# A change to a kernel

A Trainium2 kernel in Tile for eight cores. Each change is traced through the code before it is run; then its result is given, and at the end why.

## The inputs

From the reference program:

~~~python
D_MODEL = 1024
BATCH = 1
SEQ = 256
DEPTH = 2
CHUNK = 64
Q_BLOCK = 128
ROPE_THETA = 10000.0
RMS_EPS = 1e-6
D_FF = 2816
DA_HEADS = 4
DA_HEAD_DIM = 64
DA_V_DIM = 2 * DA_HEAD_DIM
DA_WIDTH = DA_HEADS * DA_V_DIM
ML_HEADS = 4
ML_QK_DIM = 64
ML_V_DIM = 128
ML_WIDTH = ML_HEADS * ML_V_DIM
ML_CONV = 4
ML_QK_COLS = 2 * ML_HEADS * ML_QK_DIM
MIX_WIDTH = DA_WIDTH + ML_WIDTH
COLS = (DA_HEADS * 2 * DA_HEAD_DIM, DA_HEADS * 2 * DA_HEAD_DIM, DA_WIDTH,
        ML_QK_COLS, ML_WIDTH, ML_WIDTH, 2 * ML_HEADS)
SPLIT_IDX = tuple(int(s) for s in np.cumsum(COLS)[:-1])
IN_COLS = int(sum(COLS))
kernel_name = 'hybrid_diffattn_mlstm_macaron'
_drawn_inputs = setup_float32
def setup_float32(seed: int = 0) -> dict:
    key = jax.random.key(0)
    ks = jax.random.split(key, 13)
    f32 = jnp.float32
    x = jax.random.normal(ks[0], (BATCH, SEQ, D_MODEL), f32)
    ffn_w_in = jax.random.normal(ks[1], (DEPTH, 2, D_MODEL, 2 * D_FF), f32) * D_MODEL ** -0.5
    ffn_w_out = jax.random.normal(ks[2], (DEPTH, 2, D_FF, D_MODEL), f32) * D_FF ** -0.5
    norm_gains = 1.0 + 0.05 * jax.random.normal(ks[3], (DEPTH, 6, D_MODEL), f32)
    mix_w_in = jax.random.normal(ks[4], (DEPTH, D_MODEL, IN_COLS), f32) * D_MODEL ** -0.5
    mix_w_out = jax.random.normal(ks[5], (DEPTH, MIX_WIDTH, D_MODEL), f32) * MIX_WIDTH ** -0.5
    da_lambda = 0.1 * jax.random.normal(ks[6], (DEPTH, 4, DA_HEAD_DIM), f32)
    da_subln_g = 1.0 + 0.05 * jax.random.normal(ks[7], (DEPTH, DA_V_DIM), f32)
    ml_conv_w = jax.random.normal(ks[8], (DEPTH, ML_CONV, ML_QK_COLS), f32) * ML_CONV ** -0.5
    ml_conv_b = 0.01 * jax.random.normal(ks[9], (DEPTH, ML_QK_COLS), f32)
    ml_gate_b = jnp.concatenate([
        0.1 * jax.random.normal(ks[10], (DEPTH, ML_HEADS), f32),
        jax.random.uniform(ks[11], (DEPTH, ML_HEADS), f32, minval=3.0, maxval=6.0)], axis=-1)
    ml_norm_g = 1.0 + 0.05 * jax.random.normal(ks[12], (DEPTH, ML_V_DIM), f32)
    return {'x': x, 'ffn_w_in': ffn_w_in, 'ffn_w_out': ffn_w_out, 'norm_gains': norm_gains,
            'mix_w_in': mix_w_in, 'mix_w_out': mix_w_out, 'da_lambda': da_lambda,
            'da_subln_g': da_subln_g, 'ml_conv_w': ml_conv_w, 'ml_conv_b': ml_conv_b,
            'ml_gate_b': ml_gate_b, 'ml_norm_g': ml_norm_g}
def setup_float32(seed=0):
    import zlib
    import numpy as np
    out = dict(_drawn_inputs(seed))
    spreads = {}
    factors = {'ml_conv_b': 7.249}
    for name, (base, spread) in spreads.items():
        noise = np.random.default_rng([zlib.crc32(name.encode()), seed]).standard_normal(out[name].shape)
        drawn = base * np.exp(spread * noise) if base else spread * noise
        out[name] = __import__('jax').numpy.asarray(drawn.astype(out[name].dtype))
    for name, factor in factors.items():
        out[name] = (out[name] * factor).astype(out[name].dtype)
    return out
def setup_inputs():
    return {k: jnp.asarray(v).astype(jnp.bfloat16) for k, v in setup_float32(0).items()}
~~~

## The kernel

This version passes the check below.

~~~python
import math
import ml_dtypes
import numpy as np
import concourse.bass as bass
from concourse import mybir
BF = mybir.dt.bfloat16
F32 = mybir.dt.float32
AF = mybir.ActivationFunctionType
OP = mybir.AluOpType
AX = mybir.AxisListType
GROUPS = [list(range(8))]
NEG = -1e30
EPS = 1e-6
D, FF, SH = 1024, 2816, 352
HID = [(0, 128), (128, 128), (256, 96)]
class Driver:
    HOP = 120
    def __init__(self, filler):
        self.filler = filler
        self.log = []
        self.free, self.events, self.threads, self.n = {}, {}, [], 0
    def add(self, gen, ready=0, prio=0):
        self.n += 1
        t = dict(gen=gen, ready=ready, prio=prio, n=self.n, op=None, val=None)
        self.threads.append(t)
        self._next(t)
    def _next(self, t):
        while True:
            try:
                op = t["gen"].send(None)
            except StopIteration:
                self.threads.remove(t)
                return
            if op[0] == "T":
                t["ready"] += op[1]
            elif op[0] == "at":
                t["ready"] = max(t["ready"], op[1])
            elif op[0] == "set":
                self.events[op[1]] = t["ready"]
            elif op[0] == "go":
                self.add(op[1], t["ready"], t["prio"] + op[2])
            else:
                t["op"] = op
                return
    def run(self):
        while self.threads:
            best = None
            for t in self.threads:
                op = t["op"]
                if op[0] == "wait":
                    if op[1] not in self.events:
                        continue
                    key = (max(t["ready"], self.events[op[1]]), -1, 0, t["n"])
                else:
                    key = (max(t["ready"], self.free.get(op[0], 0)), op[2] if len(op) > 2 else t["prio"], t["ready"], t["n"])
                if best is None or key < best[0]:
                    best = (key, t)
            assert best is not None, "threads wait for each other"
            t, op = best[1], best[1]["op"]
            start = best[0][0]
            if op[0] == "wait":
                t["ready"] = start
            else:
                gap = start - self.free.get(op[0], 600)
                if op[0] == "P" and gap > 250:
                    self.filler(int(gap / 107))
                self.free[op[0]] = start + op[1]
                if op[0] == "X":
                    self.log.append(start)
                t["ready"] = start + op[1] + self.HOP
            self._next(t)
def input_shard_spec():
    return {}
def _tables():
    bf = ml_dtypes.bfloat16
    p = np.arange(128)
    ident = np.eye(128, dtype=np.float32)
    mean = np.full((128, 128), 1.0 / 1024, np.float32)
    causal = np.where(p[:, None] <= p[None, :], 0.0, NEG).astype(np.float32)
    one = np.ones((128, 128), np.float32)
    rot = np.zeros((128, 128), np.float32)
    rot[p ^ 32, p] = 1.0
    cb = np.concatenate([ident, mean, causal, one, rot], 1).astype(bf)
    inv = 10000.0 ** (-np.arange(0, 64, 2, dtype=np.float32) / 64)
    ang = np.arange(256, dtype=np.float32)[None, :] * inv[:, None].astype(np.float32)
    c, s = np.cos(ang), np.sin(ang)
    cos = np.concatenate([c, c], 0)
    sin = np.concatenate([-s, s], 0)
    rope = np.stack([np.concatenate([cos * 0.125, cos], 0), np.concatenate([sin * 0.125, sin], 0)], 1)
    km = np.zeros((64, 2, 256), np.float32)
    for st in range(2):
        km[st, 0, st * 128:st * 128 + 64] = 1.0
        km[st, 1, st * 128 + 64:st * 128 + 128] = NEG
    sel = np.zeros((8, 2), np.float32)
    sel[:4, 0] = 1.0
    sel[4:, 1] = -1.0
    return cb, rope.astype(np.float32), km.astype(bf), sel
def kernel(tc, ins, outs):
    nc = tc.nc
    x, out = ins["x"], outs[0]
    cb_np, rope_np, km_np, sel_np = _tables()
    cb_d = nc.inline_tensor(cb_np, "tab_cb")
    rope_d = nc.inline_tensor(rope_np, "tab_rope")
    km_d = nc.inline_tensor(km_np, "tab_km")
    sel_d = nc.inline_tensor(sel_np, "tab_sel")
    pid = nc.sync.partition_id()
    head, mp = pid % 4, pid // 4
    gpid = nc.gpsimd.partition_id()
    ghead = gpid % 4
    with (
        tc.sbuf_pool(name="keep", bufs=1) as keep,
        tc.sbuf_pool(name="ffw", bufs=2) as ffw,
        tc.sbuf_pool(name="work", bufs=2) as work,
        tc.sbuf_pool(name="one", bufs=1) as one,
        tc.psum_pool(name="ps", bufs=7) as psp,
        tc.psum_pool(name="fill", bufs=1) as fillp,
        tc.manual_schedule(engines={mybir.EngineType.PE, mybir.EngineType.Activation, mybir.EngineType.DVE,
                                    mybir.EngineType.Pool}),
    ):
        cnt = [0]
        def K(shape, dt, name):
            return keep.tile(shape, dt, name=name)
        def W(shape, dt, tag):
            cnt[0] += 1
            return work.tile(shape, dt, name=f"{tag}_{cnt[0]}", tag=tag)
        def W1(shape, dt, tag):
            cnt[0] += 1
            return one.tile(shape, dt, name=f"{tag}_{cnt[0]}", tag=tag)
        def P(s, shape, dt=F32):
            cnt[0] += 1
            return psp.tile(shape, dt, name=f"ps{s}_{cnt[0]}", tag="ps")
        zero = keep.tile([128, 128], BF, name="zero")
        nc.vector.memset(zero[:], 0.0)
        idle = fillp.tile([128, 512], F32, name="idle")
        def filler(n):
            for _ in range(n):
                nc.tensor.matmul(idle[:, 0:128], lhsT=zero[:], rhs=zero[:], start=True, stop=True)
        V, S, G, T = nc.vector, nc.scalar, nc.gpsimd, nc.tensor
        gdma = nc.gpsimd.dma_start
        issued = []
        def dma(out, in_, window=720):
            kb = math.prod(out.shape) * (4 if out.dtype == F32 else 2) / 1024
            if out.shape[-1] < 256:
                kb *= 2
            ins = nc.sync.dma_start(out=out, in_=in_).ins
            tot = kb
            for prev, size in reversed(issued):
                tot += size
                if tot > window:
                    tc.add_manual_dep(ins, prev.name, mybir.DependencyInfo(
                        mybir.DependencyClass.Sync, mybir.DependencyReason.DATA), reason="loads in flight")
                    break
            issued.append((ins, kb))
        epsc = K([128, 2], F32, "epsc")
        V.memset(epsc[:, 0:1], EPS)
        V.memset(epsc[:, 1:2], math.log(EPS))
        nc.scalar.preload_act_table_set("natural_log_exp_and_others")
        xs = [K([128, D], BF, f"xs{s}") for s in range(2)]
        xo = K([32, D], BF, "xo")
        cb = K([128, 640], BF, "cb")
        dma(xs[0][:], x[0, 0:128, :], 4000)
        nc.scalar.dma_start(out=cb[:], in_=cb_d[:, :])
        gr = K([100, 128], BF, "gr")
        nc.scalar.dma_start(out=gr[0:96, :], in_=ins["norm_gains"].rearrange("l i (k d) -> (l i k) d", d=128))
        gdma(out=gr[96:98, :], in_=ins["da_subln_g"][:, :])
        gdma(out=gr[98:100, :], in_=ins["ml_norm_g"][:, :])
        ident, mean, causal, oneb, rot = (cb[:, i * 128:(i + 1) * 128] for i in range(5))
        wg, wu, wo, wt, wn, wmo = {}, {}, {}, {}, {}, {}
        def load_ffn_in(l, f, part=range(4), window=720):
            for h in part:
                for nm, dst, off in (("g", wg, 0), ("u", wu, FF)):
                    t = ffw.tile([128, 2, SH], BF, name=f"w{nm}{l}{f}{h}", tag=f"w{nm}{h}")
                    dst[l, f, h] = t
                    src = ins["ffn_w_in"][l, f, h * 256:(h + 1) * 256, bass.ds(pid * SH + off, SH)]
                    dma(t[:], src.rearrange("(k p) c -> p k c", p=128), window)
        def load_ffn_out(l, f, window=720):
            for i, (o, n) in enumerate(HID):
                t = ffw.tile([128, D], BF, name=f"wo{l}{f}{i}", tag=f"wo{i}")
                wo[l, f, i] = t
                dma(t[0:n, :], ins["ffn_w_out"][l, f, bass.ds(pid * SH + o, n), :], window)
        def load_mix_in(l):
            w = ins["mix_w_in"][l]
            t = K([128, 8, 256], BF, f"wt{l}")
            n = K([128, 8, 384], BF, f"wn{l}")
            wt[l], wn[l] = t, n
            def ld(dst, c0, width, parts):
                m = 8 // parts
                for i in range(parts):
                    dma(dst[:, i * m:(i + 1) * m, :],
                        w[i * m * 128:(i + 1) * m * 128, bass.ds(c0, width)].rearrange("(k p) c -> p k c", p=128))
            ld(t[:, :, 128:192], head * 64 + 1536, 64, 1)
            ld(t[:, :, 192:256], head * 64 + 1792, 64, 1)
            ld(t[:, :, 0:64], head * 128 + mp * 64, 64, 1)
            ld(t[:, :, 64:128], head * 128 + mp * 64 + 512, 64, 1)
            ld(n[:, :, 0:128], head * 128 + 1024, 128, 2)
            ld(n[:, :, 128:256], head * 128 + 2048, 128, 2)
            ld(n[:, :, 256:384], head * 128 + 2560, 128, 2)
        def load_mix_out(l):
            for k in (4, 5, 6, 7, 0, 1, 2, 3):
                t = K([128, D], BF, f"wm{l}{k}")
                wmo[l, k] = t
                dma(t[:], ins["mix_w_out"][l, k * 128:(k + 1) * 128, :])
        load_ffn_in(0, 0, (0, 1), 4000)
        dma(xs[1][:], x[0, 128:256, :], 4000)
        load_ffn_in(0, 0, (2, 3), 4000)
        load_ffn_out(0, 0, 4000)
        for s in range(2):
            dma(xo[s * 16:(s + 1) * 16, :], x[0, bass.ds(pid * 16 + s * 128, 16), :], 4000)
        rope = K([128, 2, 256], F32, "rope")
        selc = K([128, 2], F32, "selc")
        gdma(out=selc[:], in_=sel_d[bass.ds(gpid, 1), :].partition_broadcast(128))
        lamb, cwt, cbr, gbx, wgx, qx, kx = [], [], [], [], [], [], []
        onef = K([1, 128], F32, "onef")
        V.memset(onef[:], 1.0)
        ulhs = K([1, 256], F32, "ulhs")
        def small_loads(l, put, hd):
            wgx.append(K([128, 8, 33], BF, f"wgx{l}"))
            gbx.append(K([1, 33], BF, f"gbx{l}"))
            V.memset(wgx[l][:], 0.0)
            V.memset(gbx[l][:], 0.0)
            for g, c in ((0, 32), (1, 0)):
                put(out=wgx[l][:, :, c:c + 1],
                    in_=ins["mix_w_in"][l][:, bass.ds(hd + 3072 + g * 4, 1)].rearrange("(k p) c -> p k c", p=128))
                put(out=gbx[l][:, c:c + 1], in_=ins["ml_gate_b"][l:l + 1, bass.ds(hd + g * 4, 1)])
            a, b = K([128, 256], BF, f"qx{l}"), K([128, 256], BF, f"kx{l}")
            put(out=a[64:128, :], in_=km_d[:, 0, :])
            put(out=b[64:128, :], in_=km_d[:, 1, :])
            qx.append(a)
            kx.append(b)
            t = K([128, 4], BF, f"cw{l}")
            for g in range(2):
                put(out=t[g * 64:(g + 1) * 64, :],
                    in_=ins["ml_conv_w"][l, :, bass.ds(hd * 64 + g * 256, 64)].rearrange("j c -> c j"))
            cwt.append(t)
            t = K([1, 2, 64], BF, f"cbr{l}")
            for g in range(2):
                put(out=t[:, g, :], in_=ins["ml_conv_b"][l:l + 1, bass.ds(hd * 64 + g * 256, 64)])
            cbr.append(t)
            t = K([128, 4, 64], BF, f"lam{l}")
            put(out=t[:], in_=ins["da_lambda"][l:l + 1].partition_broadcast(128))
            lamb.append(t)
        small_loads(0, gdma, ghead)
        small_loads(1, gdma, ghead)
        load_mix_in(0)
        dma(rope[:], rope_d[:, :, :])
        load_mix_out(0)
        load_ffn_in(0, 1)
        load_ffn_out(0, 1)
        load_ffn_in(1, 0)
        load_ffn_out(1, 0)
        load_mix_in(1)
        load_mix_out(1)
        load_ffn_in(1, 1)
        load_ffn_out(1, 1)
        MM = 64
        gT = K([128, 100], F32, "gT")
        gH = K([128, 96], F32, "gH")
        res = [None, None]
        flip = [0, 0]
        def gain(l, i, t=gT):
            c = (l * 6 + i) * 8
            return t[:, c:c + 8]
        def bc(g, n):
            return g.unsqueeze(2).broadcast_to([128, 8, n])
        def r16(ap):
            return ap.rearrange("p (r t) -> p r t", t=16)
        def k16(ap):
            return ap.rearrange("p (k t) -> p k t", t=16)
        def rsqrt(src, shape, scale, tag):
            ln = W(shape, F32, tag + "l")
            yield "A", 100
            S.activation(ln[:], src, AF.Ln, scale=scale, bias=epsc[:, 0:1])
            r = W(shape, F32, tag + "r")
            yield "A", 100
            S.activation(r[:], ln[:], AF.Exp, scale=-0.5)
            return r
        def start_consts():
            yield "P", 200
            gp = P(0, [128, 100], BF)
            T.transpose(gp[:], gr[:], ident[0:100, 0:100])
            yield "D", 150
            V.tensor_copy(gT[:], gp[:])
            yield "D", 150
            V.tensor_scalar(gH[:], gT[:, 0:96], 0.5, None, OP.mult)
            yield ("set", "gains")
        def warm_up():
            yield ("at", 6500)
            yield "P", 0
        def own_residual():
            yield ("at", 13500)
            yield "P", 300
            op = P(1, [128, 8, 32], BF)
            for k in range(8):
                T.transpose(op[:, k, :], xo[:, k * 128:(k + 1) * 128], ident[0:32, 0:32])
            for s in range(2):
                t = W([128, 8, 16], F32, f"res{s}")
                yield "D", 200
                V.tensor_copy(t[:], op[:, :, s * 16:(s + 1) * 16])
                res[s] = t
        def first_norm(s):
            sq = W1([128, D], BF, f"part{s}")
            ss = W([128, 1], F32, "fss")
            yield "A", 1050
            S.activation(sq[:], xs[s][:], AF.Square, accum_out=ss[:])
            r = yield from rsqrt(ss[:], [128, 1], 1.0 / 1024, f"f{s}")
            xn = W([128, D], BF, f"rv{s}")
            yield "D", 600
            V.tensor_scalar(xn[:], xs[s][:], r[:], None, OP.mult)
            h = W([128, 8, 8, 16], BF, f"hT{s}")
            g = gain(0, 0)
            yield ("wait", "gains")
            for q in range(2):
                yield "P", 450
                tp = P(s, [128, 4, 128], BF)
                for k in range(4):
                    T.transpose(tp[:, k, :], xn[:, (q * 4 + k) * 128:(q * 4 + k + 1) * 128], ident)
                yield "D", 600
                V.tensor_tensor(h[:, :, q * 4:q * 4 + 4, :].rearrange("p r k t -> p k r t"),
                                tp[:].rearrange("p k (r t) -> p k r t", t=16),
                                g[:, q * 4:q * 4 + 4].unsqueeze(2).unsqueeze(3).broadcast_to([128, 4, 8, 16]), OP.mult)
            return h
        def exchange(dst, src, s, ns, **pat):
            yield "T", 380
            yield "X", ns
            with tc.collective(replica_groups=GROUPS, shared_outs=[dst], sems=1, stream=f"st{s}") as cc:
                (recv,) = cc.sems
                inc = cc.remote_dma_broadcast_einops(dst, src, remote_sem=recv, **pat)
                cc.wait_inc(recv, inc, acquire=[dst])
            yield "T", 100
        def mm4(n):
            return n * MM
        def ffn(l, f, s, h):
            hid = []
            if (l, f, s) == (0, 0, 0):
                gus = [[P(s, [128, 128]) for _ in range(2)] for _ in HID]
                for q in range(4):
                    for i, (o, n) in enumerate(HID):
                        yield "P", 4 * MM
                        for j, wsrc in enumerate((wg, wu)):
                            for k in range(q * 2, q * 2 + 2):
                                T.matmul(r16(gus[i][j][0:n, :]), lhsT=wsrc[l, f, q][:, k % 2, o:o + n], rhs=h[:, :, k, :],
                                         start=k == 0, stop=k == 7)
                        if q == 3:
                            hd = W([128, 128], BF, f"hd{s}{i}")
                            hid.append(hd)
                            yield ("go", silu_mul(gus[i][0][:], gus[i][1][:], hd, n, (l, f, s, i)), -1)
            for i, (o, n) in enumerate(() if hid else HID):
                gu = P(s, [128, 2, 128])
                for j, wsrc in enumerate((wg, wu)):
                    for kk in range(2):
                        yield "P", 4 * MM
                        for k in range(kk * 4, kk * 4 + 4):
                            T.matmul(r16(gu[0:n, j, :]), lhsT=wsrc[l, f, k // 2][:, k % 2, o:o + n], rhs=h[:, :, k, :],
                                     start=k == 0, stop=k == 7)
                hd = W([128, 128], BF, f"hd{s}{i}")
                hid.append(hd)
                yield ("go", silu_mul(gu[:, 0, :], gu[:, 1, :], hd, n, (l, f, s, i)), -1)
            part = W1([128, 8, 8, 16], BF, f"part{s}")
            dps = [P(s, [128, 4, 128]) for _ in range(2)]
            for i, (o, n) in enumerate(HID):
                yield ("wait", (l, f, s, i))
                for q in range(2):
                    yield "P", 4 * MM, -3 + s
                    for dd in range(4):
                        d = q * 4 + dd
                        T.matmul(dps[q][:, dd, :], lhsT=wo[l, f, i][0:n, d * 128:(d + 1) * 128], rhs=hid[i][0:n, :],
                                 start=i == 0 and dd == 0, stop=i == 2 and dd == 3)
                    if i == 2:
                        yield ("go", evac(part, dps[q], q * 2, (l, f, s, "e", q * 2)), -1)
                        yield ("go", evac(part, dps[q], q * 2 + 1, (l, f, s, "e", q * 2 + 1)), -1)
            for q in range(4):
                yield ("wait", (l, f, s, "e", q))
            rv = W([128, 8, 128], BF, f"rv{s}")
            yield from exchange(rv[:], part[:].rearrange("p s k t -> p s (k t)"), s, 728, rearrange="R p S f -> S p R f")
            H = P(s, [128, 128])
            for rr in range(2):
                yield "P", 4 * MM, -4
                for r in range(rr * 4, rr * 4 + 4):
                    T.matmul(H[:], lhsT=ident, rhs=rv[:, r, :], start=r == 0, stop=r == 7)
            return H
        def gate_up(gate, up, pr, n, ev):
            yield "D", 200
            V.tensor_copy(pr[0:n, :], up[0:n, :])
            yield "D", 200
            V.tensor_tensor(pr[0:n, :], gate[0:n, :], pr[0:n, :], OP.mult)
        def silu_mul(gate, up, hd, n, ev):
            s, i = ev[2], ev[3]
            e = W([128, 128], F32, f"se{s}")
            pr = W([128, 128], F32, f"sg{s}")
            yield ("go", gate_up(gate, up, pr, n, ev), 0)
            yield "A", 160
            S.activation(e[0:n, :], gate[0:n, :], AF.Exp, scale=-1.0)
            yield "A", 180
            S.activation(e[0:n, :], e[0:n, :], AF.Ln, bias=1.0)
            yield "A", 180
            S.activation(e[0:n, :], e[0:n, :], AF.Exp, scale=-1.0)
            yield "D", 200
            V.tensor_tensor(hd[0:n, :], e[0:n, :], pr[0:n, :], OP.mult)
            yield ("set", ev)
        def evac(part, dp, q, ev):
            o_ap = part[:, :, q * 2:q * 2 + 2, :].rearrange("p s k t -> p k s t")
            i_ap = dp[:, q % 2 * 2:q % 2 * 2 + 2, :].rearrange("p k (s t) -> p k s t", t=16)
            if q % 2 == 0:
                yield "A", 270
                S.activation(o_ap, i_ap, AF.Copy)
            else:
                yield "D", 340
                V.tensor_copy(o_ap, i_ap)
            yield ("set", ev)
        def colstat(s, sq, n=16):
            yield "P", 230, -4
            ms = idle[:, 128 + s * 64 + flip[s] * 32:128 + s * 64 + flip[s] * 32 + n]
            flip[s] ^= 1
            for k in range(8):
                T.matmul(ms, lhsT=mean, rhs=sq[:, k, :], start=k == 0, stop=k == 7)
            return ms
        def hg_of(H, hg, g):
            yield "D", 200
            V.tensor_tensor(hg[:], k16(H[:]), bc(g, 16), OP.mult)
        def post(l, s, H, gi, half, nxt):
            sq = W([128, 8, 16], BF, f"psq{s}")
            yield "A", 160
            S.activation(sq[:], k16(H[:]), AF.Square)
            hg = W([128, 8, 16], F32, f"hg{s}")
            yield ("go", hg_of(H, hg, gain(l, gi, gH if half else gT)), 0)
            ms = yield from colstat(s, sq)
            rs = yield from rsqrt(ms, [128, 16], 1.0, f"n{s}")
            t = W([128, 8, 16], F32, f"pt{s}")
            yield "D", 200
            V.tensor_tensor(t[:], hg[:], rs[:].unsqueeze(1).broadcast_to([128, 8, 16]), OP.mult)
            if nxt is None:
                fo = W([128, 16, 8], BF, f"fo{s}")
                yield "D", 200
                V.tensor_tensor(fo[:].rearrange("p t k -> p k t"), t[:], res[s][:], OP.add)
                return fo
            r = W([128, 8, 16], F32, f"res{s}")
            yield "D", 200
            V.tensor_tensor(r[:], t[:], res[s][:], OP.add)
            res[s] = r
            sq2 = W([128, 8, 16], BF, f"psq2{s}")
            yield "A", 160
            S.activation(sq2[:], r[:], AF.Square)
            xg = W([128, 8, 16], F32, f"xg{s}")
            yield ("go", xg_of(r, xg, gain(*nxt)), 0)
            ms2 = yield from colstat(s, sq2)
            rs2 = yield from rsqrt(ms2, [128, 16], 1.0, f"n{s}")
            hn = W([128, 8, 16], BF, f"hn{s}")
            yield "D", 200
            V.tensor_tensor(hn[:], xg[:], rs2[:].unsqueeze(1).broadcast_to([128, 8, 16]), OP.mult)
            h = W([128, 8, 8, 16], BF, f"hT{s}")
            yield from exchange(h[:].rearrange("p r k t -> p r (k t)"), hn[:].rearrange("p k t -> p (k t)"), s, 728,
                                repeat="R p f -> S p R f")
            return h
        def xg_of(r, xg, g):
            yield "D", 200
            V.tensor_tensor(xg[:], r[:], bc(g, 16), OP.mult)
        mc = {}
        def mix_consts(l, at):
            yield ("at", at)
            yield ("wait", "gains")
            if l:
                yield ("wait", "rep1")
            lam_init = 0.8 - 0.6 * math.exp(-0.3 * l)
            pr = W([128, 2, 64], F32, "lpr")
            yield "D", 200
            V.tensor_tensor(pr[:], lamb[l][:, 0:4:2, :], lamb[l][:, 1:4:2, :], OP.mult)
            sm = W([128, 2], F32, "lsm")
            yield "D", 200
            V.tensor_reduce(sm[:], pr[:], AX.X, OP.add)
            ex = W([128, 2], F32, "lex")
            yield "A", 100
            S.activation(ex[:], sm[:], AF.Exp)
            lam = W([128, 1], F32, "llam")
            yield "D", 100
            V.tensor_tensor(lam[:], ex[:, 0:1], ex[:, 1:2], OP.subtract)
            coef = K([128, 1], F32, f"coef{l}")
            yield "D", 100
            V.tensor_scalar(lam[:], lam[:], lam_init, selc[:, 1:2], OP.add, OP.mult)
            yield "D", 100
            V.tensor_tensor(coef[:], lam[:], selc[:, 0:1], OP.add)
            cwf = K([128, 4], F32, f"cwf{l}")
            yield "D", 100
            V.tensor_copy(cwf[:], cwt[l][:])
            dj = K([128, 4, 128], BF, f"dj{l}")
            for j in range(4):
                yield "D", 130
                V.tensor_scalar(dj[:, j, :], ident, cwf[:, j:j + 1], None, OP.mult)
            gs = K([128, 1], F32, f"gs{l}")
            yield "D", 100
            V.tensor_scalar(gs[:], gT[:, 96 + l:97 + l], 1.0 - lam_init, None, OP.mult)
            xc = K([128, 3 + 256], BF, f"xc{l}")
            yield "D", 100
            V.memset(xc[:, 0:3], 0.0)
            mc[l] = dict(
                coef=coef, dj=dj, gs=gs, xc=xc, mqk=K([64, 2, 256], BF, f"mqk{l}"), mlg=gT[:, 98 + l:99 + l],
                v=K([128, 2, 256], BF, f"vv{l}"), sc=K([1, 2, 256], F32, f"scan{l}"), uc={},
            )
            yield ("set", ("mc", l))
        def mix_gate(l, s, h, ev, out):
            c = mc[l]
            tk = slice(s * 128, (s + 1) * 128)
            gp = P(s, [33, 128])
            for kk in range(2):
                yield "P", 4 * MM
                for k in range(kk * 4, kk * 4 + 4):
                    T.matmul(r16(gp[:]), lhsT=wgx[l][:, k, :], rhs=h[:, :, k, :], start=k == 0, stop=False)
            T.matmul(gp[:], lhsT=gbx[l][:], rhs=oneb[0:1, :], start=False, stop=True)
            a = W([1, 128], F32, "ga")
            yield "A", 160
            S.activation(a[:], gp[0:1, :], AF.Abs)
            ig = W([1, 128], F32, "gi")
            yield "D", 200
            V.tensor_copy(ig[:], gp[32:33, :])
            e = W([1, 128], F32, "ge")
            yield "A", 160
            S.activation(e[:], a[:], AF.Exp, scale=-1.0)
            ln = W([1, 128], F32, "gl")
            yield "A", 160
            S.activation(ln[:], e[:], AF.Ln, bias=1.0)
            lf = W([1, 128], F32, "gf")
            yield "D", 200
            V.scalar_tensor_tensor(lf[:], gp[0:1, :], 0.0, ln[:], OP.min, OP.subtract)
            sc = c["sc"]
            b0 = 0.0 if s == 0 else sc[:, 0, 127:128]
            m0 = 0.0 if s == 0 else sc[:, 1, 127:128]
            if s:
                yield ("wait", (l, 0, "scan"))
            yield "D", 350
            V.tensor_tensor_scan(sc[:, 0, tk], onef[0:1, :], lf[:], b0, OP.mult, OP.add)
            yield "D", 350
            V.tensor_tensor_scan(sc[:, 1, tk], lf[:], ig[:], m0, OP.add, OP.max)
            yield ("set", ev + ("scan",))
            yield "D", 200
            V.tensor_tensor(ulhs[0:1, tk], ig[:], sc[:, 0, tk], OP.subtract)
            nM = W([1, 128], F32, "nM")
            yield "D", 200
            V.tensor_tensor(nM[:], sc[:, 0, tk], sc[:, 1, tk], OP.subtract)
            yield ("go", mix_ucol(l, s, ev, sc[:, 1, tk], out), 0)
            yield "P", (2 * s + 1) * 270 + 70, -2
            ub = P(s, [128, s + 1, 128])
            for j in range(s + 1):
                T.matmul(ub[:, j, :], lhsT=onef[0:1, :], rhs=nM[:], start=True, stop=j < s)
            T.matmul(ub[:, s, :], lhsT=ident, rhs=causal, start=False, stop=True)
            ee = W([128, s + 1, 128], F32, f"ee{s}")
            yield ("wait", ev + ("uc",))
            yield ("wait", (l, 0, "uc"))
            for j in range(s + 1):
                yield "A", 180
                S.activation(ee[:, j, :], ub[:, j, :], AF.Exp, bias=c["uc"][j][:])
            out["ee"] = ee
            yield ("set", ev + ("ee",))
        def mix_ucol(l, s, ev, m, out):
            c = mc[l]
            yield "P", 80, -2
            up = idle[:, 384 + s:385 + s]
            T.matmul(up, lhsT=ulhs[:, s * 128:(s + 1) * 128], rhs=onef[0:1, 0:1], start=True, stop=True)
            uc = W([128, 1], F32, f"uc{s}")
            yield "A", 100
            S.activation(uc[:], up, AF.Copy)
            c["uc"][s] = uc
            yield ("set", ev + ("uc",))
            fr = W([1, 128], BF, "fr")
            yield "A", 160
            S.activation(fr[:], m, AF.Exp, scale=-2.0, bias=epsc[0:1, 1:2])
            yield "P", MM
            fl = P(s, [128, 128])
            T.matmul(fl[:], lhsT=oneb[0:1, :], rhs=fr[:], start=True, stop=True)
            out["fl"] = fl
            yield ("set", ev + ("fl",))
        def mix_o(l, s, h, ev, out):
            c = mc[l]
            hk = W1([128, 8, 128], BF, f"part{s}")
            yield "D", 340
            V.tensor_copy(hk[:].rearrange("p k (r t) -> p r k t", t=16), h[:])
            n1 = P(s, [128, 256])
            for kk in range(4):
                yield "P", 4 * MM, 2 + 4 * s
                for k in range(kk * 2, kk * 2 + 2):
                    T.matmul(n1[:], lhsT=hk[:, k, :], rhs=wn[l][:, k, 0:256], start=k == 0, stop=k == 7)
            yield "A", 270
            S.activation(c["v"][:, s, :], n1[:], AF.Copy)
            yield ("set", ev + ("v",))
            mo = P(s, [128, 128])
            for kk in range(2):
                yield "P", 4 * MM, 2 + 4 * s
                for k in range(kk * 4, kk * 4 + 4):
                    T.matmul(r16(mo[:]), lhsT=wn[l][:, k, 256:384], rhs=h[:, :, k, :], start=k == 0, stop=k == 7)
            so = W([128, 128], F32, "so")
            yield "A", 160
            S.activation(so[:], mo[:], AF.Exp, scale=-1.0)
            yield "A", 160
            S.activation(so[:], so[:], AF.Ln, bias=1.0)
            sg = W([128, 128], F32, "sg")
            yield "A", 160
            S.activation(sg[:], so[:], AF.Exp, scale=-1.0)
            out["sg"] = sg
            yield ("set", ev + ("sg",))
        def mix_ml(l, s, h, ev, out, snd):
            c = mc[l]
            nb = s + 1
            tk = slice(s * 128, (s + 1) * 128)
            p3 = P(s, [128, 128])
            for kk in range(2):
                yield "P", 4 * MM
                for k in range(kk * 4, kk * 4 + 4):
                    T.matmul(r16(p3[:]), lhsT=wt[l][:, k, 128:256], rhs=h[:, :, k, :], start=k == 0, stop=k == 7)
            xc = c["xc"]
            yield "A", 160
            S.activation(xc[:, 3 + s * 128:3 + (s + 1) * 128], p3[:], AF.Copy)
            yield ("set", ev + ("xc",))
            yield ("wait", (l, 0, "xc"))
            cv = P(s, [64, 2, 128])
            yield "P", 10 * MM
            for g in range(2):
                for j in range(4):
                    T.matmul(cv[:, g, :], lhsT=c["dj"][:, j, g * 64:(g + 1) * 64], rhs=xc[:, s * 128 + j:s * 128 + j + 128],
                             start=j == 0, stop=False)
                T.matmul(cv[:, g, :], lhsT=cbr[l][0:1, g, :], rhs=oneb[0:1, :], start=False, stop=True)
            ce = W([64, 2, 128], F32, "ce")
            yield "A", 270
            S.activation(ce[:], cv[:], AF.Exp, scale=-1.0)
            yield "A", 270
            S.activation(ce[:], ce[:], AF.Ln, bias=1.0)
            cr = W([64, 2, 128], F32, "cr")
            yield "A", 270
            S.activation(cr[:], ce[:], AF.Exp, scale=-1.0)
            mqk = c["mqk"]
            yield "D", 340
            V.tensor_tensor(mqk[:, :, tk], cr[:], cv[:], OP.mult)
            yield ("set", ev + ("mqk",))
            yield ("wait", (l, 0, "mqk"))
            yield "P", nb * MM
            sm = P(s, [128, nb, 128])
            for j in range(nb):
                T.matmul(sm[:, j, :], lhsT=mqk[:, 1, j * 128:(j + 1) * 128], rhs=mqk[:, 0, tk], start=True, stop=True)
            yield ("wait", ev + ("ee",))
            ww = W([128, nb, 128], BF, f"ww{s}")
            yield "D", 200 * nb
            V.scalar_tensor_tensor(ww[:], sm[:], 0.125, out["ee"][:], OP.mult, OP.mult)
            yield ("wait", ev + ("v",))
            yield ("wait", (l, 0, "v"))
            yield "P", 2 * nb * MM
            nd = P(s, [128, 2, 128])
            for j in range(nb):
                T.matmul(nd[:, 0, :], lhsT=c["v"][:, j, 128:256], rhs=ww[:, j, :], start=j == 0, stop=j == s)
            for j in range(nb):
                T.matmul(nd[:, 1, :], lhsT=oneb, rhs=ww[:, j, :], start=j == 0, stop=j == s)
            sq = W([128, 128], BF, "zsq")
            yield "A", 160
            S.activation(sq[:], nd[:, 0, :], AF.Square)
            d2 = W([128, 128], F32, "zd2")
            yield "A", 160
            S.activation(d2[:], nd[:, 1, :], AF.Square)
            yield ("wait", ev + ("fl",))
            yield ("wait", ev + ("sg",))
            yield "P", MM
            ms = P(s, [128, 128])
            T.matmul(ms[:], lhsT=mean, rhs=sq[:], start=True, stop=True)
            yield "D", 200
            V.scalar_tensor_tensor(d2[:], d2[:], EPS, out["fl"][:], OP.mult, OP.max)
            yield "D", 200
            V.scalar_tensor_tensor(d2[:], ms[:], 8.0, d2[:], OP.mult, OP.add)
            yield "A", 160
            S.activation(d2[:], d2[:], AF.Ln)
            za = W([128, 128], F32, "za")
            yield "D", 200
            V.scalar_tensor_tensor(za[:], nd[:, 0, :], c["mlg"], out["sg"][:], OP.mult, OP.mult)
            yield "A", 160
            S.activation(d2[:], d2[:], AF.Exp, scale=-0.5)
            yield "D", 200
            V.tensor_tensor(snd[:, :, 1, :], r16(za[:]), r16(d2[:]), OP.mult)
            yield ("set", ev + ("ml",))
        def rope_cos(t1, p1, tk):
            yield "D", 200
            V.tensor_tensor(t1[:], p1[:], rope[:, 0, tk], OP.mult)
        def mix_da(l, s, h, ev, snd):
            c = mc[l]
            nb = s + 1
            nk = nb * 128
            tk = slice(s * 128, (s + 1) * 128)
            p1 = P(s, [128, 128])
            for kk in range(2):
                yield "P", 4 * MM
                for k in range(kk * 4, kk * 4 + 4):
                    T.matmul(r16(p1[:]), lhsT=wt[l][:, k, 0:128], rhs=h[:, :, k, :], start=k == 0, stop=k == 7)
            pb = W([128, 128], BF, f"pb{s}")
            yield "A", 160
            S.activation(pb[:], p1[:], AF.Copy)
            t1 = W([128, 128], F32, "rt1")
            yield ("go", rope_cos(t1, p1, tk), 0)
            yield "P", MM
            p2 = P(s, [128, 128])
            T.matmul(p2[:], lhsT=rot, rhs=pb[:], start=True, stop=True)
            t2 = W([128, 128], F32, "rt2")
            yield "D", 200
            V.tensor_tensor(t2[:], p2[:], rope[:, 1, tk], OP.mult)
            yield "D", 200
            V.tensor_tensor(qx[l][0:64, tk], t1[0:64, :], t2[0:64, :], OP.add)
            yield "D", 200
            V.tensor_tensor(kx[l][0:64, tk], t1[64:128, :], t2[64:128, :], OP.add)
            yield ("set", ev + ("kx",))
            yield ("wait", (l, 0, "kx"))
            yield "P", nb * MM
            sd = P(s, [128, nk])
            T.matmul(sd[:], lhsT=qx[l][:, tk], rhs=kx[l][:, 0:nk], start=True, stop=True)
            nm = W([128, 1], F32, "nm")
            yield "D", 200 * nb
            V.tensor_reduce(nm[:], sd[:], AX.X, OP.max, negate=True)
            pe = W([128, nk], BF, f"pe{s}")
            sl = W([128, 1], F32, "sl")
            yield "A", 100 + 160 * nb
            S.activation(pe[:], sd[:], AF.Exp, bias=nm[:], accum_out=sl[:])
            rl = W([128, 1], F32, "rl")
            yield "D", 80
            V.reciprocal(rl[:], sl[:])
            dg = W([128, 128], BF, "dg")
            yield "D", 200
            V.tensor_scalar(dg[:], ident, rl[:], c["coef"][:], OP.mult, OP.mult)
            yield "P", nb * MM
            tpd = P(s, [128, nb, 128])
            for j in range(nb):
                T.matmul(tpd[:, j, :], lhsT=pe[:, j * 128:(j + 1) * 128], rhs=dg[:], start=True, stop=True)
            pT = W([128, nb, 128], BF, f"pT{s}")
            yield "A", 30 + 130 * nb
            S.activation(pT[:], tpd[:], AF.Copy)
            yield ("wait", ev + ("v",))
            yield ("wait", (l, 0, "v"))
            yield "P", nb * MM
            oT = P(s, [128, 128])
            for j in range(nb):
                T.matmul(oT[:], lhsT=c["v"][:, j, 0:128], rhs=pT[:, j, :], start=j == 0, stop=j == s)
            yield "A", 160
            S.activation(snd[:, :, 0, :], r16(oT[:]), AF.Copy)
            yield ("set", ev + ("da",))
        def mixer(l, s, h):
            c = mc[l]
            ev = (l, s)
            out = {}
            snd = W([128, 8, 2, 16], BF, f"snd{s}")
            yield ("go", mix_gate(l, s, h, ev, out), 0)
            yield ("go", mix_ml(l, s, h, ev, out, snd), 0)
            yield ("go", mix_da(l, s, h, ev, snd), 0)
            yield ("go", mix_o(l, s, h, ev, out), 0)
            yield ("wait", ev + ("ml",))
            yield ("wait", ev + ("da",))
            yield ("set", ev + ("snd",))
            rc = W([128, 8, 2, 16], BF, f"rc{s}")
            yield from exchange(rc[:].rearrange("p r a t -> p r (a t)"), snd[:].rearrange("p r a t -> p r (a t)"), s, 182,
                                rearrange="R p S f -> S p R f")
            o = W([128, 4, 16], F32, f"oo{s}")
            yield "D", 140
            V.tensor_tensor(o[:], rc[:, 0:4, 0, :], rc[:, 4:8, 0, :], OP.add)
            osq = W([128, 4, 16], BF, f"osq{s}")
            yield "A", 130
            S.activation(osq[:], o[:], AF.Square)
            H = P(s, [128, 128])
            om = idle[:, 256 + s * 64:320 + s * 64]
            yield "P", 50
            T.matmul(om, lhsT=mean, rhs=osq[:].rearrange("p n t -> p (n t)"), start=True, stop=True)
            ors = yield from rsqrt(om, [128, 64], 8.0, f"o{s}")
            yy = W([128, 4, 16], BF, f"yy{s}")
            yield "D", 200
            V.scalar_tensor_tensor(yy[:], o[:], c["gs"][:], ors[:].rearrange("p (n t) -> p n t", t=16), OP.mult, OP.mult)
            for d in range(8):
                if d % 4 == 0:
                    yield "P", 880
                for kk in range(8):
                    k = (kk + 4) % 8
                    rhs = yy[:, k, :] if k < 4 else rc[:, k - 4, 1, :]
                    T.matmul(H[:, d * 16:(d + 1) * 16], lhsT=wmo[l, k][:, d * 128:(d + 1) * 128], rhs=rhs,
                             start=kk == 0, stop=kk == 7)
            return H
        def finish(s, fo):
            tp = P(s, [128, 128], BF)
            yield "P", 100
            T.transpose(tp[:], fo[:].rearrange("p t k -> p (t k)"), ident)
            ft = W([128, 128], BF, f"ft{s}")
            yield "D", 200
            V.tensor_copy(ft[:], tp[:])
            fin = W([128, 8, 128], BF, f"rv{s}")
            yield from exchange(fin[:], ft[:], s, 728, repeat="R p f -> S p R f")
            dst = out[0, s * 128:(s + 1) * 128, :].rearrange("(r t) (k d) -> (t k) r d", t=16, d=128)
            nc.sync.dma_start(out=dst, in_=fin[:])
        def stream(s):
            yield ("at", 2900 + 3300 * s)
            h = yield from first_norm(s)
            if s == 0:
                yield ("at", 7500)
            for l in range(2):
                H = yield from ffn(l, 0, s, h)
                h = yield from post(l, s, H, 1, True, (l, 2))
                yield ("wait", ("mc", l))
                H = yield from mixer(l, s, h)
                h = yield from post(l, s, H, 3, False, (l, 4))
                H = yield from ffn(l, 1, s, h)
                yield ("set", f"rep{l + 1}{'' if s else 'a'}")
                h = yield from post(l, s, H, 5, True, (1, 0) if l == 0 else None)
            yield from finish(s, h)
        drv = Driver(filler)
        drv.add(start_consts(), 2500)
        drv.add(warm_up())
        drv.add(stream(0), 0, 0)
        drv.add(stream(1), 0, 4)
        drv.add(own_residual())
        drv.add(mix_consts(0, 15000))
        drv.add(mix_consts(1, 30000))
        drv.run()
~~~

## The check

Each version is built for the chip and then run in the instruction-level simulator with its race detector on. The run must end, and the outputs must be finite and agree with the reference within bounds. A version can fail by a data race, a semaphore race, a deadlock, NaN or inf, wrong values, a read of memory that it has not written, or a refusal by the build. The simulator fills memory that was never written with NaN and refuses most reads of bytes that still belong to an earlier tile. Tile gives a tile its slot at its first write; tiles of one tag take their slots in the order in which the code first writes them, while other ready work may be reordered; a deadlock over slots is found when the kernel is built. The race detector takes semaphore waits and drains, with what follows from them, as order. Queue order serves between TensorE's matmuls and transposes, except in the row-tile case below; on another engine it does not order a compute instruction's write after an earlier compute instruction's read, whatever the distance. It also counts as data races, when nothing orders them, two engines on one PSUM bank and 32-partition quadrant, reads included; two matmuls from different row tiles of one tiling mode into one bank and quadrant; and two Pool instructions in which different Q7 cores both read or both write the same 16 partitions, the cores being counted from each operand's start partition. A wait on an engine's compute instruction covers its earlier compute instructions. Most reads of SBUF or PSUM bytes last written under another tensor's name are refused, padding included.

## Change 1, to the kernel above

~~~diff
--- before.py
+++ after.py
@@ -21,7 +21,7 @@
         self.free, self.events, self.threads, self.n = {}, {}, [], 0
     def add(self, gen, ready=0, prio=0):
         self.n += 1
-        t = dict(gen=gen, ready=ready, prio=prio, n=self.n, op=None, val=None)
+        t = dict(gen=gen, ready=ready, prio=prio, n=self.n, op=None, last=None)
         self.threads.append(t)
         self._next(t)
     def _next(self, t):
@@ -32,8 +32,10 @@
                 self.threads.remove(t)
                 return
             if op[0] == "T":
+                t["last"] = None
                 t["ready"] += op[1]
             elif op[0] == "at":
+                t["last"] = None
                 t["ready"] = max(t["ready"], op[1])
             elif op[0] == "set":
                 self.events[op[1]] = t["ready"]
@@ -52,14 +54,15 @@
                         continue
                     key = (max(t["ready"], self.events[op[1]]), -1, 0, t["n"])
                 else:
-                    key = (max(t["ready"], self.free.get(op[0], 0)), op[2] if len(op) > 2 else t["prio"], t["ready"], t["n"])
+                    ready = t["ready"] - (self.HOP if op[0] == "P" and t["last"] == "P" else 0)
+                    key = (max(ready, self.free.get(op[0], 0)), op[2] if len(op) > 2 else t["prio"], t["ready"], t["n"])
                 if best is None or key < best[0]:
                     best = (key, t)
             assert best is not None, "threads wait for each other"
             t, op = best[1], best[1]["op"]
             start = best[0][0]
             if op[0] == "wait":
-                t["ready"] = start
+                t["ready"], t["last"] = start, None
             else:
                 gap = start - self.free.get(op[0], 600)
                 if op[0] == "P" and gap > 250:
@@ -68,6 +71,7 @@
                 if op[0] == "X":
                     self.log.append(start)
                 t["ready"] = start + op[1] + self.HOP
+                t["last"] = op[0]
             self._next(t)
 def input_shard_spec():
     return {}
~~~

### Trace

1. The hunks, in order.
 - `add`: the unused field `val` becomes `last=None`.
 - `_next`: a "T" or "at" clears `last`.
 - `run`, key: a thread whose last engine op was "P" and whose next is "P" is compared with `t["ready"] - HOP`.
 - `run`, wait: `last` becomes None.
 - `run`, after an op: `last = op[0]`.
 No tile, tag, bank, shape, AP or semaphore line is edited. Only the emission order and the filler counts can move.

2. Is the new clock sound? Take a "P" of 256 at start 7500: `free["P"]=7756`, `ready=7876`, `last="P"`. The next key has ready 7756, so start is max(7756, free) = 7756. The start never falls below `free`, so `gap` stays at least 0 and `filler(int(gap / 107))` never gets a negative count. "set" and "go" leave `last` alone, which only shifts time. Every thread dict holds `last` before `run` reads it. Closed.

3. Does the first FFN overfill the "ps" tag? `gus` opens 6 tiles of the 7. Formerly each 120 gap let a stream 1 op (prio 4) in; now stream 0 runs 12 ops from 7500 to about 10572 back to back, prio 0. Stream 1's transpose tile `tp` becomes ready near 8530 (6200+1170+440+720) and loses until then. If it did get in, it would be the seventh tile, and its reader is a DVE multiply that needs no later matmul. The `gus` readers (`gate_up`, `silu_mul`) also need no later matmul after the q==3 ops. No cycle here.

4. Does a mixer hold seven tiles that each need a later matmul? In one stream, gp, p3 and p1 run at prio 0 and n1/mo at prio 2. The third key field is still the full `t["ready"]`, so equal-priority threads alternate: gp kk0, p3 kk0, p1 kk0, then the kk1 halves. That is three partial tiles, plus perhaps one n1. Later ones include fl and nd, held until `ms`; nd's `ms` is allocated only after `("wait", ev + ("sg",))`. Stream 1's FFN adds two `dps`, or one partial gu. Four partials plus two is six. The late pairs, fl and nd of both streams, make four, leaving three for the others, such as n1 or mo. Low-priority threads now slip in less often, so partial tiles tend to fall in number. A full replay of the event order is not possible by hand, so this bound is not exact.

5. Can interleaving break an accumulation? The Trainium skill's PSUM page says a `first_mm` clears the bits of the whole bank in the quadrants written. Groups that span yields (gp, p3, p1, n1, mo, gus, gu, dps, H) each lie in their own ps tile. In gu the j=0 group ends before j=1 starts, in one thread. In `idle`, `colstat` emits its 8 matmuls with no yield between, so neither filler nor the other stream's group can land inside. Closed by `for k in range(8): T.matmul(ms, ...)`.

6. Are there cross-thread reads ordered by time alone? `res[s]` is set by `own_residual`, from 13500 to about 14200. Stream 0 now reaches it earlier: 10572, plus silu about 1200, down-projection about 1500, evacuation, exchange over 1200, H, one statistic; roughly 17000. Still after. The `mc` entries, v, kx, scan, ee and fl use explicit waits.

7. `gate_up` writes `pr` in two DVE ops, and `silu_mul` reads it after three ACT ops with no wait. If gate_up is ready at r, the final multiply is ready no earlier than r+880, and the second DVE op at r+320. A DVE backlog above 560 would be needed. Stream 0's two DVE evacuations give up to 680 for stream 1, but their ACT partners, 270 each, also delay stream 1's ACT chain. So the margin holds as far as it can be estimated. `hg_of`, `xg_of` and `rope_cos` are single ops with an earlier ready and equal priority, so they go first.

8. Exchanges: the order of "X" may change, but every core builds the same program, and each stream has its own `stream=f"st{s}"`. Work tags with two slots (sg, ce, rt1) are still reached in s0, s1, s0 order by data dependence.

9. Weighing: semaphores, WAR and bank order come from Tile, whichever order is emitted. The riskiest points are step 4's slot count and step 7's untimed read; step 4's in-bank completion and `t["ready"]` as tie-break make both likely to hold. The forecast is a pass.

Verdict before the run: it passes the check (chance of passing: 82 in 100).

### Result

The version deadlocked.

~~~text
concourse.bass_interp.DeadlockException: Deadlock detected!
Tile se0_29_484 (needed by I-498, InstActivation from kernel.py::396) is waiting for a slot of tag 'se0' of pool 'work' (bufs=2); all of that tag's slots are held by se0_23_468, se0_26_475.
Tile sg0_30_485 (needed by I-499, InstTensorCopy from kernel.py::387) is waiting for a slot of tag 'sg0' of pool 'work' (bufs=2); all of that tag's slots are held by sg0_24_469, sg0_27_476.
Tile wg100_257 (needed by I-258, InstDMACopy from kernel.py::149) is waiting for a slot of tag 'wg0' of pool 'ffw' (bufs=2); all of that tag's slots are held by wg000_135, wg010_235.
If the tiles on a line above must be live at the same time, raise bufs= for their tag or give some of them another tag.
Core 0, ins I-260, InstDMACopy from kernel.py::149 deadlocked waiting for instruction I-258, InstDMACopy from kernel.py::149 to start in instruction I-260
Core 0, ins I-262, InstDMACopy from kernel.py::149 deadlocked waiting for instruction I-260, InstDMACopy from kernel.py::149 to start in instruction I-262
Core 0, ins I-272, InstDMACopy from kernel.py::149 deadlocked waiting for instruction I-264, InstDMACopy from kernels/t
~~~

## Trying a fix

The message, whose last line is cut, names `se0_29` and `sg0_30`: the third `e` and `pr` of stream 0's first FFN. `e` takes its slot at the first Exp, `pr` at the first copy; both slots are held until `silu_mul`'s last multiply. The new `ready` line packs the q == 3 matmuls, so the three threads start at 10180, 10436 and 10692. At 10776 ACT picks piece 2's first Exp, ready 10692, before piece 1's Ln and piece 0's last Exp. DVE copies piece 2's `pr` at 10836; piece 0's multiply is ready only at 11416. Both in-order queues block on releases behind themselves. The `wg0` line follows, since `wg000` has later readers. If this order is kept, the repair must let three pieces live: splitting both tags by `i % 2` supplies this and keeps the clock, for stream 1 too.

~~~diff
--- before.py
+++ after.py
@@ -390,6 +390,6 @@
         def silu_mul(gate, up, hd, n, ev):
             s, i = ev[2], ev[3]
-            e = W([128, 128], F32, f"se{s}")
-            pr = W([128, 128], F32, f"sg{s}")
+            e = W([128, 128], F32, f"se{s}{i % 2}")
+            pr = W([128, 128], F32, f"sg{s}{i % 2}")
             yield ("go", gate_up(gate, up, pr, n, ev), 0)
             yield "A", 160
~~~

Pieces 0 and 2 get the two slots of one tag and piece 1 has its own, so no first write waits inside an FFN. The four extra tags cost 4 x 2 x 512 bytes, 4 KiB per partition, on roughly 191 KiB counted, within about 208. In the first FFN each `pr` is complete before its last multiply is emitted. The remaining risk is a later order fault that this one hid, chiefly the seven `ps` slots in the mixers, which are not replayed here. Chance of passing: 71 in 100.

The patched version passed the check.

The run confirms that splitting both tags by `i % 2` ends the slot deadlock, without a chip run. The patch cures the fault for the check. It gives up 4 KiB of SBUF per partition by the try's count, and no overlap. Stream 1's split was not tested alone. "start at 10180, 10436 and 10692", "At 10776", "at 10836" and "ready only at 11416" are each 310 low, since `first_norm` makes stream 0 ready at 7810, not 7500. The order stands.

## Why change 1 failed

The rule comes from the message and the code: a third tile of a two-slot tag can be written only after the first tile's last reader, unless the second tile is finished with sooner, which it is not here, so neither that reader nor an op that it waits for may stand behind the write on a queue that `manual_schedule` keeps in order. For `sg0` the multiply itself stands behind the write on DVE; for `se0` it is piece 0's last Exp, which the multiply needs, that stands behind piece 2's first Exp on Activation. Before the change, stream 1 filled the HOP gaps and spaced the q==3 ops 512 apart: i=0's multiply was ready 972 after its thread's start, ahead of i=2 at 1024.

On a chip. The build stops while the instructions are being ordered, so no program exists and nothing reaches a chip.

The trace in hindsight. Step 8 went wrong: "Work tags with two slots (sg, ce, rt1) are still reached in s0, s1, s0 order by data dependence" skips the per-stream tags `f"se{s}"` and `f"sg{s}"`, which one stream writes three times with no dependence between i=0's multiply and i=2's first write. Step 7 looked at these very threads, but only for one i; its "no earlier than r+880" holds as a lower bound, but Activation contention among the three makes it r+1236. Comparing r+512, when i=2 is ready, with that, against `bufs=2`, would have shown the cycle.

Step 9's "come from Tile, whichever order is emitted" assumed that Tile can always satisfy a slot wait; it cannot when each release that could free a slot of the tag, or an op that the release waits for, is emitted later on the same queue and `manual_schedule` keeps that queue in order.

Step 3 counted only "ps" slots. Its start of 7500 is also wrong: the last multiply of stream 0's `first_norm` ends at 7690 and HOP makes the stream ready at 7810, so the twelve ops end at 10882, not 10572. Its "each 120 gap let a stream 1 op (prio 4) in" is too broad: the gap after the first op, 8066 to 8186, came before stream 1's transpose was ready at 8530. Step 6 carries the same 10572; its conclusion does not depend on it. The patched version passed, so no second fault showed.

To carry over. When a change moves emission order in a manually scheduled kernel, for each tag with more writes per phase than slots check that neither the oldest tile's last reader nor any op that it waits for stands behind the write that needs its slot on an in-order queue, with ready times recomputed for all the overlapping threads. A last reader on another queue may be emitted after that write, if nothing that it waits for is behind the write.
